# A change to a kernel

A Trainium2 kernel in raw Bass. Each change is traced through the code before it is run; then its result is given, and at the end why.

## The inputs

From the reference program:

~~~python
D_MODEL = 1024
BATCH = 1
SEQ = 512
DEPTH = 2
GRID_W = 64
CTX_LEN = 256
N_MIXERS = 2
CHUNK_A = 128
D_A = 2 * D_MODEL
GROUPS_A = 8
RET_HEADS = 4
RET_DK = D_MODEL // RET_HEADS
RET_DV = 2 * RET_DK
RET_CHUNK = 128
QK_W = RET_HEADS * RET_DK
V_W = RET_HEADS * RET_DV
B_IN_W = 2 * QK_W + 3 * V_W
ROPE_BASE = 10000.0
D_FF = 4 * D_MODEL
LN_EPS = 1e-5
DN_ALPHA = (2 * DEPTH) ** 0.25
DN_BETA = (8 * DEPTH) ** -0.25
N_A_LAYERS = (DEPTH + 1) // 2
N_B_LAYERS = DEPTH // 2
kernel_name = 'hybrid_gmlp_retention_deepnorm_dit'
_drawn_inputs = setup_inputs
def setup_inputs(seed: int = 0) -> dict:
    key = jax.random.key(seed)
    ks = jax.random.split(key, 26)
    f32 = jnp.float32
    def nrm(k, shape, scale=1.0):
        return jax.random.normal(k, shape, f32) * scale
    h_idx = jnp.arange(RET_HEADS, dtype=f32)
    decay_base = -(5.0 + h_idx) * jnp.log(2.0)
    return {
        'x': nrm(ks[0], (BATCH, SEQ, D_MODEL)),
        'c': nrm(ks[1], (BATCH, D_MODEL)),
        'ctx': nrm(ks[2], (BATCH, CTX_LEN, D_MODEL)),
        'c_ctx': nrm(ks[3], (D_MODEL,)),
        'ada_w': nrm(ks[4], (DEPTH, D_MODEL, 6 * D_MODEL), D_MODEL ** -0.5),
        'ada_b': nrm(ks[5], (DEPTH, 6 * D_MODEL), 0.02),
        'ln1_g': 1.0 + nrm(ks[6], (DEPTH, D_MODEL), 0.02),
        'ln1_b': nrm(ks[7], (DEPTH, D_MODEL), 0.02),
        'ln2_g': 1.0 + nrm(ks[8], (DEPTH, D_MODEL), 0.02),
        'ln2_b': nrm(ks[9], (DEPTH, D_MODEL), 0.02),
        'ffn_w1': nrm(ks[10], (DEPTH, D_MODEL, D_FF), D_MODEL ** -0.5),
        'ffn_w2': nrm(ks[11], (DEPTH, D_FF, D_MODEL), D_FF ** -0.5 * DN_BETA),
        'a_w_in': nrm(ks[12], (N_A_LAYERS, D_MODEL, 2 * D_A), D_MODEL ** -0.5),
        'a_b_in': nrm(ks[13], (N_A_LAYERS, 2 * D_A), 0.02),
        'a_ln_g': 1.0 + nrm(ks[14], (N_A_LAYERS, D_A), 0.02),
        'a_ln_b': nrm(ks[15], (N_A_LAYERS, D_A), 0.02),
        'a_w_s': nrm(ks[16], (N_A_LAYERS, GROUPS_A, CHUNK_A, CHUNK_A), CHUNK_A ** -0.5),
        'a_b_s': 1.0 + nrm(ks[17], (N_A_LAYERS, GROUPS_A, CHUNK_A), 0.02),
        'a_w_out': nrm(ks[18], (N_A_LAYERS, D_A, D_MODEL), D_A ** -0.5 * DN_BETA),
        'b_w_in': nrm(ks[19], (N_B_LAYERS, D_MODEL, B_IN_W), D_MODEL ** -0.5),
        'b_decay': jnp.broadcast_to(decay_base, (N_B_LAYERS, 2, RET_HEADS)) + nrm(ks[20], (N_B_LAYERS, 2, RET_HEADS), 0.05),
        'b_w_out': nrm(ks[21], (N_B_LAYERS, V_W, D_MODEL), V_W ** -0.5 * DN_BETA),
    }
def setup_inputs(seed=0):
    import zlib
    import numpy as np
    out = dict(_drawn_inputs(seed))
    spreads = {}
    factors = {'a_b_in': 8.0, 'a_ln_g': 8.0, 'a_ln_b': 8.0, 'a_b_s': 8.0}
    for name, (base, spread) in spreads.items():
        noise = np.random.default_rng([zlib.crc32(name.encode()), seed]).standard_normal(out[name].shape)
        drawn = base * np.exp(spread * noise) if base else spread * noise
        out[name] = jnp.asarray(drawn.astype(out[name].dtype))
    for name, factor in factors.items():
        out[name] = (out[name] * factor).astype(out[name].dtype)
    return out
~~~

## The kernel

This version passes the check below. Parts that the changes do not touch are left out, as marked.

~~~python
import math
from contextlib import ExitStack
import concourse.bass as bass
from concourse import mybir
F32 = mybir.dt.float32
F32R = mybir.dt.float32r
ACT = mybir.ActivationFunctionType
ALU = mybir.AluOpType
P = 128
D = 1024
KC = D // P
LAT, CTX = 4, 2
TILES0 = LAT + CTX
TOK0 = TILES0 * P
TOKL = LAT * P
# ... lines 16 to 20 left out
CH = 4
PIECES_A = 2048 // 512
PIECES_F = 4096 // 512
UNIT = 1024
RAW, SPL = 4, 2
SLOTS_M0, SLOTS_M1 = 8, 4
WIDE_M0, WIDE_M1 = 1024, 6 * D // (4096 // 512)
def _down(tiles, unit):
    out = []
    for half in range(2):
# ... lines 31 to 44 stand in the diff
    return [(f"rows{group}", rows, "A") if n == KC - 1 else (f"mod{group}.{n}", None, None) for n in units]
def _tokens(name, tiles, unit):
    return [(f"unit{unit + q}", None, None) for q in range(3)] + [(f"{name}{t}", t, {"v": "D"}.get(name, "A"))
# ... lines 48 to 64 stand in the diff
_V0 += _mod(2, range(4, 8), 6) + [(f"v{t}", t, "D") for t in range(3, 6)] + [("cols2", 7, "D")]
_V = [("unit0", None, None)] + _mod(0, range(2)) + [("unit1", None, None)] + _mod(0, range(2, 4))
_V += [("unit2", None, None)] + _mod(0, range(4, 8), 6) + [(f"v{t}", t, "D") for t in range(6)] + [("cols0", 7, "D")]
_GMLP = []
# ... lines 69 to 71 left out
_FFN0 = _UP0[0] + _mod(0, range(3)) + _UP0[1] + _mod(0, range(3, 6)) + _UP0[2] + _mod(0, range(6, 8), 4) + _UP0[3]
_FFN0 += [("cols0", 5, "D")]
_FFN1 = [(f"up{c}.0", 4 + c, "A") for c in range(CH)]
_HEAD = [("q0", 4, "D"), ("q1", 5, "D"), ("k0", 6, "D"), ("kc0", 2, "D"), ("k1", 7, "D"), ("kc1", 3, "D")]
# ... lines 76 to 80 left out
PHASES = [
    ("v0", 1, _V0, dict(units=4, stage=2 * KC, full=2 * KC, mods=3)),
# ... lines 83 to 101 stand in the diff
ORDER = [p[0] for p in PHASES]
TRIPS = {p[0]: p[1] for p in PHASES}
STEPS = {p[0]: p[2] for p in PHASES}
PER = {}
for _n, _t, _s, _k in PHASES:
    PER[_n] = dict(step=len(_s), A=sum(s[2] == "A" for s in _s), D=sum(s[2] == "D" for s in _s), units=0, mods=0,
                   stage=0, full=0, add=0)
    PER[_n].update(_k)
BASE = {}
_sum = dict.fromkeys(PER["v"], 0)
for _n in ORDER:
    BASE[_n] = dict(_sum)
# ... lines 114 to 116 left out
def count(kind, phase, i, j):
    return i * PER[phase][kind] + (BASE[phase][kind] + j + 1)
def before(kind, phase, i=0):
    return i * PER[phase][kind] + BASE[phase][kind]
def step_of(phase, i, label):
    return count("step", phase, i, [s[0] for s in STEPS[phase]].index(label))
def drained(phase, i, label):
    steps = STEPS[phase]
    at = [s[0] for s in steps].index(label)
    who = steps[at][2]
    mine = [s[0] for s in steps if s[2] == who]
    if phase in ("heads", "headz"):
        for order in (("kc0", "kc1", "k0", "k1"), ("y2", "ob0")):
            if label in order:
                first = min(mine.index(x) for x in order)
                return who, count(who, phase, i, first + order.index(label))
    return who, count(who, phase, i, mine.index(label))
# ... lines 134 to 137 left out
    at = [s[0] for s in steps].index(label)
    bank = steps[at][1]
# ... lines 140 to 155 left out
def build(nc, w_units, mod0_units, mod1_units, xT_d, x_d, ctx_d, cols_d, cvec_d, wsT_d, bs_d, bv_d, ln_d, decay_d, dist_d, rope_d,
          small_d, out_d):
    keep = ExitStack()
    with keep:
# ... lines 160 to 163 left out
        hT_hi = sb("hT_hi", [P, KC, TOK0], F32R)
        hT_lo = sb("hT_lo", [P, KC, TOK0], F32R)
# ... lines 166 to 170 left out
        stage = sb("stage", [P, 2, 512])
        rbuf = sb("rbuf", [P, 2, 512])
# ... lines 173 to 201 left out
        act_hi0 = sb("act_hi0", [P, CH, TOK0], F32R, layer0)
        act_lo0 = sb("act_lo0", [P, CH, TOK0], F32R, layer0)
# ... lines 204 to 214 left out
        xw0_hi = sb("xw0_hi", [P, 3, UNIT], F32R, in_ffn0)
        xw0_lo = sb("xw0_lo", [P, 3, UNIT], F32R, in_ffn0)
# ... lines 217 to 226 left out
        act_hi1 = pa_hi[:, 0:CH * 512].rearrange("p (c t) -> p c t", c=CH)
        act_lo1 = pa_lo[:, 0:CH * 512].rearrange("p (c t) -> p c t", c=CH)
# ... lines 229 to 243 left out
        xw1_hi = sb("xw1_hi", [P, 3, UNIT], F32R, layer1)
        xw1_lo = sb("xw1_lo", [P, 3, UNIT], F32R, layer1)
        layer1.close()
        bank = [keep.enter_context(nc.psum_tensor(f"bank{b}", [P, 512], F32)) for b in range(8)]
# ... lines 248 to 260 left out
        lo_done = sem("lo_done")
        pe_step = sem("pe_step")
        act_drain = sem("act_drain")
        dve_drain = sem("dve_drain")
        stage_full = sem("stage_full")
        stage_hi = sem("stage_hi")
        stage_lo = sem("stage_lo")
# ... lines 268 to 270 left out
        rows_out = sem("rows_out")
# ... lines 272 to 299 left out
        COLS = {"ln0a": (colS, colB), "ln0b": (colS, colB), "ln1a": (colS1, colB1)}
# ... lines 301 to 306 left out
            return gate_lat if t < LAT else gate_ctx
# ... lines 308 to 319 stand in the diff
            return before("mods", phase, i) + (g - (BASE["ffn0"]["mods"] if phase in ("ffn0", "ffn0z") else 0))
# ... lines 321 to 335 left out
        UNIT_END = {
# ... lines 337 to 341 left out
            "heads": ["q0", "q1", "kc0", "kc1", "unit4", "unit5", "unit6", f"v{TILES0 - 1}", "unit8", "unit9",
                      "unit10", f"gf{LAT - 1}", "unit12", "unit13", "unit14", f"gb{LAT - 1}", "unit16",
                      f"down0.{LAT - 1}", "unit18", f"down1.{LAT - 1}"],
# ... lines 345 to 350 stand in the diff
            def weights(u, i=0, per=0):
                if u >= RAW:
                    sp.wait_ge(lo_done, i * per + (u - RAW + 1))
                sp.dma_start(raw[:, u % RAW, :], w_units[i * per + u]).then_inc(w_in[u % RAW], 16)
# ... lines 355 to 364 left out
            def store_gate(r, layer, part, groups):
                for v in range(groups):
                    sp.dma_start(rows_d[r, v, :].rearrange("(j p) -> p j", p=P),
                                 modc[:, layer, 8 * part:8 * part + 8, v], allow_slow_non_contiguous=True)                        .then_inc(rows_out, 16)
# ... lines 369 to 399 left out
            for k in range(4):
                weights(4 + k)
                for n in (2 * k, 2 * k + 1):
# ... lines 403 to 408 stand in the diff
                    for n in (2 * k, 2 * k + 1):
# ... lines 410 to 413 left out
            sp.wait_ge(pe_step, step_of("v", 2, "rows0"))
            sp.dma_start(wsT[:, :, :], wsT_d).then_inc(const_in, 16)
# ... lines 416 to 424 stand in the diff
                    weights(at + RAW + k, i, 8)
            at = BASE["ffn0"]["units"]
            for u in range(at - RAW, at):
                weights(u)
            sp.wait_ge(pe_step, step_of("gmlpz", 0, "s3.1"))
            load_lnbc(lnbc0, 0)
            for n in range(SLOTS_M1):
# ... lines 432 to 437 stand in the diff
                for k in range(8):
# ... lines 439 to 452 left out
            sp.wait_ge(dve_drain, drained("ffn0z", 0, f"down1.{LAT - 1}")[1])
            load_gate(2, 1)
            def weights_from(first, n):
                with nc.sync.Fori(0, n // RAW) as i:
                    for k in range(RAW):
# ... lines 458 to 464 stand in the diff
            weights(at)
            weights(at + 1)
            sp.wait_ge(dve_drain, drained("headz", 0, "down1.0")[1])
# ... lines 468 to 481 left out
        def _(pe):
            def free(phase, i, label):
                for who, value in occupants(phase, i, label):
                    pe.wait_ge(DRAIN[who], value)
            def mm3(out, s_hi, s_lo, m_hi, m_lo, first, last):
                nc.tensor.matmul(out, s_hi, m_hi, start=first, stop=False)
                nc.tensor.matmul(out, s_hi, m_lo, start=False, stop=False)
                return nc.tensor.matmul(out, s_lo, m_hi, start=False, stop=last)
# ... lines 490 to 526 left out
            def down(phase, i, k0, tiles, a_hi, a_lo, ready, late=None):
                for half in range(2):
                    for q in range(2):
# ... lines 530 to 532 left out
                        def part(t, kks):
                            for kk in kks:
                                c = 2 * q + kk
                                if half == 0:
                                    ready(c, t)
                                if c == 0:
                                    free(phase, i, f"down{half}.{t}")
                                tt = slice(t * P, (t + 1) * P)
                                n = slice(kk * 512, (kk + 1) * 512)
                                last = mm3(bank[t][:, :], a_hi[:, c, tt], a_lo[:, c, tt], hi[:, n],
                                           lo[:, n], c == 0, c == CH - 1)
                            return last
# ... lines 545 to 560 left out
                        elif half == 0 and q == 1:
                            for t in range(tiles):
                                part(t, [0])
                            for t in range(tiles):
                                part(t, [1]).then_inc(pe_step, 1)
                        else:
                            for t in range(tiles):
                                last = part(t, [0, 1])
                                if q == 1:
# ... lines 570 to 576 stand in the diff
                    k = k0 + 2 * half + q
                    if k not in seen:
                        seen.add(k)
                        pe.wait_ge(lo_done, before("units", phase) + (k + 1))
                    hi, lo = halves_of(phase, k)
# ... lines 582 to 601 left out
                for n, t in enumerate(order):
                    if t >= LAT:
# ... lines 604 to 613 stand in the diff
            def mods(phase, i, g, units, rows):
# ... lines 615 to 636 left out
            def ln(phase, g, kcs):
                t0, t1 = LN_GROUPS[phase][g]
                if g == 0:
                    pe.wait_ge(xn_ready, XN_BASE[phase] + (t1 - t0))
                else:
# ... lines 642 to 648 stand in the diff
                                                   res(t)[:, kc * P:(kc + 1) * P], ident[:, :])
                    last.then_inc(pe_step, 1)
# ... lines 651 to 661 left out
            def part(g, units):
                return lambda: mods("v0", 0, g, units, 6)
# ... lines 664 to 669 left out
                def part(units):
                    return lambda: mods("v", i, 0, units, 6)
# ... lines 672 to 679 left out
            for p in range(PIECES_A):
# ... lines 681 to 693 left out
                def ready(c, t):
                    if t in (0, 3):
                        pe.wait_ge(stage_lo, count("stage", phase, i, 2 * c + t // 3))
# ... lines 697 to 704 stand in the diff
                    feature_unit(phase, p, c, [(f"up{c}.0", 0, HALF0), (f"up{c}.1", HALF0, TOK0)],
# ... lines 706 to 709 left out
                def ready(c, t):
                    if t in (0, 3):
                        pe.wait_ge(stage_lo, count("stage", phase, p, 2 * c + t // 3))
# ... lines 713 to 724 stand in the diff
                             ln_between("ln0b") if fresh else None)
# ... lines 726 to 750 left out
                def transpose_y(t):
                    free(phase, h, f"y{t}")
                    pe.wait_ge(y_step, n * 8 + (LAT + LAT - t))
                    for j in range(CH):
                        last = nc.tensor.transpose(bank[4 + t][:, j * P:(j + 1) * P], y[:, t, j * P:(j + 1) * P],
                                                   ident[:, :])
                    last.then_inc(pe_step, 1)
# ... lines 758 to 770 left out
                def ready(c, t):
                    if c is None:
                        transpose_y(0)
                    if c == 0:
                        pe.wait_ge(*named(drained(phase, h, f"y{t}")))
# ... lines 776 to 804 stand in the diff
                for c in range(2 if first else 0, CH):
                    feature_unit(phase, p, c, [(f"up{c}.0", 0, TOKL)])
# ... lines 807 to 818 stand in the diff
        def _(act):
            def split_hi(phase, i, k, used):
                if isinstance(i, int) and count("units", phase, i, k) > TOTAL["units"]:
                    return
                s, value = unit_in(phase, i, k)
                act.wait_ge(w_in[s], value)
                if used is not None:
                    act.wait_ge(pe_step, used)
                nc.scalar.activation(halves_of(phase, k)[0], raw[:, s, :], ACT.Copy).then_inc(hi_done, 1)
            def stage_split(phase, i, j, out, width):
                q = BASE[phase]["stage"] + j
                src = stage[:, q % 2, 0:width]
                if len(out.shape) == 3:
                    src = src.rearrange("p (a b) -> p a b", a=out.shape[1])
                nc.scalar.activation(out, src, ACT.Copy).then_inc(stage_hi, 1)
            def used_unit(phase, i, k):
                return step_of(phase, i, UNIT_END[phase][k])
            def mod_rows(phase, i, g, out, b, used):
                act.wait_ge(pe_step, step_of(phase, i, f"rows{g}"))
# ... lines 838 to 847 stand in the diff
            def ln(phase, last_phase, next_phase):
                for n, t in enumerate(LN_ORDER[phase][:LN_ACT[phase]]):
# ... lines 850 to 859 stand in the diff
                    v, w = (0 if t0 < LAT else 1), (t1 - t0) * P
                    for kc in range(0, KC, 2):
# ... lines 862 to 868 stand in the diff
                                             bias=shift[:, kc, v:v + 1], scale=scale[:, kc, v:v + 1])\
                            .then_inc(act_drain, 1)
                        b, at = ln_at(phase, g, odd)
# ... lines 872 to 878 stand in the diff
            act.wait_ge(cvec_in, 16)
# ... lines 880 to 924 left out
            for p in range(PIECES_A):
                phase, i = ("gmlp", p) if p < PIECES_A - 1 else ("gmlpz", 0)
                begin = before("step", phase, i)
                for c in range(CH):
# ... lines 929 to 936 left out
                    for g in range(2):
                        j = 2 * c + g
                        act.wait_ge(stage_full, count("full", phase, i, j))
# ... lines 940 to 942 left out
                else:
# ... lines 944 to 957 stand in the diff
                        j = groups * c + g
                        q = BASE[phase]["stage"] + j
                        act.wait_ge(pe_step, step_of(phase, i, f"up{c}.{g}"))
                        act.wait_ge(stage_full, before("full", phase, i) + (j - 1))
                        b = bank[6 + g] if groups == 2 else bank[4 + c]
                        nc.scalar.activation(rbuf[:, q % 2, 0:width], b[:, 0:width], ACT.Relu).then_inc(act_drain, 1)
                    for g in range(groups):
                        j = groups * c + g
                        act.wait_ge(stage_full, count("full", phase, i, j))
# ... lines 967 to 973 stand in the diff
                ffn("ffn0", p, 2, HALF0, act_hi0)
# ... lines 975 to 977 left out
            def head(phase, i, h):
# ... lines 979 to 1028 left out
                if phase == "heads":
                    split_hi(phase, i, 17, used_unit(phase, i, 15))
# ... lines 1031 to 1036 stand in the diff
                    nc.scalar.activation(gs[:, t, :], bank[t][:, :], ACT.Silu).then_inc(act_drain, 1)
                for t in reversed(range(LAT)):
                    act.wait_ge(pe_step, step_of(phase, i, f"y{t}"))
# ... lines 1040 to 1044 left out
                        split_hi(phase, i, k, used_unit(phase, i, k - 2))
            with nc.scalar.Fori(0, HEADS - 1) as h:
# ... lines 1047 to 1054 stand in the diff
        def _(dve):
            tt = nc.vector.tensor_tensor
            ts = nc.vector.tensor_scalar
            stt = nc.vector.scalar_tensor_tensor
            def f32(ap):
                return ap.bitcast(F32)
            def split_lo(phase, i, k):
                if isinstance(i, int) and count("units", phase, i, k) > TOTAL["units"]:
                    return
                dve.wait_ge(hi_done, count("units", phase, i, k))
                s, _ = unit_in(phase, i, k)
                hi, lo = halves_of(phase, k)
                tt(lo, raw[:, s, :], f32(hi), ALU.subtract).then_inc(lo_done, 1)
# ... lines 1068 to 1113 left out
            def normalise(phase, t, ready):
                dve.wait_ge(rstd_ready, BASE_STAT[phase] + t + 1)
                ts(res(t), res(t), mv[:, t, 0:1], rstd[:, t:t + 1], ALU.subtract, ALU.mult).then_inc(ready, 1)
            def negative_bias(phase, n):
                if n < LN_ACT[phase]:
                    t = LN_ORDER[phase][n]
# ... lines 1120 to 1147 stand in the diff
                e = BASE[phase]["add"] + half * tiles + t
                dve.wait_ge(pe_step, step_of(phase, i, f"down{half}.{t}"))
                if not (isinstance(i, int) and e + i * PER[phase]["add"] < 2):
                    dve.wait_ge(res_added, count("add", phase, i, half * tiles + t) - 2)
# ... lines 1152 to 1176 left out
            def second_half(phase, n, ln_phase):
                t = LN_ORDER[ln_phase][n]
                dve.wait_ge(res_added, before("add", phase) + 2 * n + 2)
                statistics([res(t)[:, 512:1024]], t, BASE_STAT[ln_phase] + n, 1)
            def normalise(ln_phase, n):
# ... lines 1182 to 1202 stand in the diff
                order = LN_ORDER["ln1b"]
# ... lines 1204 to 1207 left out
                def shift(t, c):
# ... lines 1209 to 1317 left out
            for p in range(PIECES_A):
# ... lines 1319 to 1344 left out
                    down(phase, i, CH, TILES0, lambda: normalise_v(p + 1))
# ... lines 1346 to 1359 stand in the diff
                        j = groups * c + g
                        q = BASE[phase]["stage"] + j
                        st = stage_slot(phase, i, j, width)
                        dve.wait_ge(act_drain, drained(phase, i, f"up{c}.{g}")[1])
# ... lines 1364 to 1368 left out
                if phase == "ffn0":
# ... lines 1370 to 1376 stand in the diff
            dve.wait_ge(gate_in, 64)
            with nc.vector.Fori(0, PIECES_F - 1) as p:
                ffn("ffn0", p, 2, HALF0, act_hi0, act_lo0, TILES0)
            dve.wait_ge(dve_drain, before("D", "ffn0z"))
# ... lines 1381 to 1389 stand in the diff
            dve.wait_ge(dec_in, 32)
            dve.wait_ge(lg_dve, 6)
            def head(phase, i, h):
                def rotate(r, a, b, scale, j, at_q):
                    t1, t2 = bank[a[1]][:, :], bank[b[1]][:, :]
# ... lines 1395 to 1459 left out
                split_lo(phase, i, 17)
# ... lines 1461 to 1466 stand in the diff
                       f32(act_hi1[:, :, t * P:(t + 1) * P]), ALU.subtract).then_inc(dve_drain, 1)
# ... lines 1468 to 1485 left out
                if phase == "heads":
                    down(phase, i, 16, LAT)
                    split_lo(phase, i, 21)
# ... lines 1489 to 1499 stand in the diff
        @block.gpsimd
        def _(pool):
# ... lines 1502 to 1513 left out
                    pool.wait_ge(res_added, count("add", phase, i, j) - 2 * tiles)
                r = res(t)[:, half * 512:(half + 1) * 512]
                gt(r, r, gy[:, e % 2, :], ALU.add).then_inc(res_added, 1)
            def add(phase, i, tiles):
                for half in range(2):
                    for t in range(tiles):
                        add_one(phase, i, half, t, tiles)
# ... lines 1521 to 1534 left out
            def ln(phase, k, lnbc, tiles):
                pool.wait_ge(lnbc_scaled, k + 1)
                pool.wait_ge(stage_lo, before("stage", phase) + 2 * KC)
                for t in range(tiles):
                    for h in range(2):
                        c = slice(h * 512, (h + 1) * 512)
                        gt(res(t)[:, c], res(t)[:, c], lnbc[:, 0, c], ALU.mult).then_inc(res_mul, 1)
                        pool.wait_ge(res_mul, 2 * (BASE_RES[phase] - TILES0 + t) + h + 1)
                        last = gt(res(t)[:, c], res(t)[:, c], lnbc[:, 1, c], ALU.add)
                    last.then_inc(res_base, 1)
# ... lines 1545 to 1573 left out
            pool.wait_ge(y_step, 8 * HEADS)
# ... lines 1575 to 1581 stand in the diff
    import numpy as _np
# ... lines 1583 to 1652 left out
~~~

## The check

Each version is built for the chip and then run in the instruction-level simulator with its race detector on. The run must end, and the outputs must be finite and agree with the reference within bounds. A version can fail by a data race, a semaphore race, a deadlock, NaN or inf, wrong values, a read of memory that it has not written, or a refusal by the build. The simulator fills memory that was never written with NaN and refuses most reads of bytes that still belong to an earlier tile. The race detector takes semaphore waits and drains, with what follows from them, as order. Queue order serves between TensorE's matmuls and transposes, except in the row-tile case below; on another engine it does not order a compute instruction's write after an earlier compute instruction's read, whatever the distance. It also counts as data races, when nothing orders them, two engines on one PSUM bank and 32-partition quadrant, reads included; two matmuls from different row tiles of one tiling mode into one bank and quadrant; and two Pool instructions in which different Q7 cores both read or both write the same 16 partitions, the cores being counted from each operand's start partition. A wait on an engine's compute instruction covers its earlier compute instructions. Most reads of SBUF or PSUM bytes last written under another tensor's name are refused, padding included.

## Change 1, to the kernel above

~~~diff
--- before.py
+++ after.py
@@ -31,14 +31,19 @@
         out.append((f"unit{unit + 2 * half}", None, None))
         out += [(f"down{half}.{t}", t, "D") for t in range(tiles)]
     return out
-def _blocks(order, unit, half1, swept):
+def _blocks(order, unit, half1, swept, phase=None):
     out = []
+    early = [(f"ln0.{kc}", ln_at(phase, 0, kc)[0], "AD"[kc]) for kc in range(2)] if phase else []
     for n, t in enumerate(order):
         if n == swept:
             out.append((f"unit{unit}", None, None))
+        if t == order[-1] and len(order) > LAT:
+            out += early
         out.append((f"down0.{t}", t if t < LAT else half1[t] - 1, "D"))
         if t == order[-1]:
             out.append((f"unit{unit + 2}", None, None))
+            if len(order) == LAT:
+                out += early
         out.append((f"down1.{t}", half1[t], "D"))
     return out
 def _mod(group, units, rows=None):
@@ -48,17 +53,21 @@
                                                                   for t in range(tiles)]
 LN_GROUPS = {"ln0a": [(0, LAT), (LAT, TILES0)], "ln0b": [(0, LAT), (LAT, TILES0)], "ln1a": [(2, LAT), (0, 2)]}
 LN_ORDER = {"ln0a": list(range(TILES0)), "ln0b": list(range(TILES0)), "ln1a": [3, 2, 1, 0], "ln1b": [0, 1, 2, 3]}
-LN_ACT = {"ln0a": 4, "ln0b": 4, "ln1a": 3}
+LN_ACT = {"ln0a": 4, "ln0b": 4, "ln1a": 2}
+LAST_OF = {"ln0a": "gmlpz", "ln0b": "ffn0z", "ln1a": "headz"}
 LN_BANKS = {"ln0a": ([4, 5, 2, 3], [0, 1, 4, 5]), "ln0b": ([6, 7, 2, 3], [0, 1, 6, 7]),
             "ln1a": ([1, 2, 3, 7], [0, 6, 1, 2])}
 HALF1 = {"gmlpz": {0: 4, 1: 5, 2: 4, 3: 5, 4: 3, 5: 1}, "ffn0z": {0: 4, 1: 5, 2: 4, 3: 5, 4: 3, 5: 1},
          "headz": {3: 7, 2: 6, 1: 7, 0: 6}, "ffn1z": {0: 4, 1: 5, 2: 6, 3: 7}}
+def ln_in(phase, g, kc):
+    return LAST_OF[phase] if g == 0 and kc < 2 else phase
 def ln_at(phase, g, kc):
     t0, t1 = LN_GROUPS[phase][g]
     banks = LN_BANKS[phase][g]
     return (banks[kc % 4], 0) if t1 - t0 == 4 else (banks[kc // 2], kc % 2 * 2 * P)
 def _ln(phase):
-    return [(f"ln{g}.{kc}", ln_at(phase, g, kc)[0], "AD"[kc % 2]) for g in range(2) for kc in range(KC)]
+    return [(f"ln{g}.{kc}", ln_at(phase, g, kc)[0], "AD"[kc % 2]) for g in range(2) for kc in range(KC)
+            if (g, kc) not in ((0, 0), (0, 1))]
 _V0 = _mod(0, range(8), 6) + [("cols0", 7, "D")]
 _V0 += _mod(1, range(4)) + [("unit0", None, None)] + _mod(1, range(4, 8), 6) + [("cols1", 7, "D")]
 _V0 += [("unit1", None, None), ("unit2", None, None)] + _mod(2, range(4)) + [(f"v{t}", t, "D") for t in range(3)]
@@ -83,19 +92,20 @@
     ("v", 3, _V, dict(units=4, mods=1)),
     ("rowsum", 1, [("rs0", 4, "A"), ("rs1", 5, "A")], {}),
     ("gmlp", PIECES_A - 1, _GMLP + _down(TILES0, 4), dict(units=8, stage=2 * CH, full=2 * CH, add=2 * TILES0)),
-    ("gmlpz", 1, _GMLP + _blocks(LN_ORDER["ln0a"], 4, HALF1["gmlpz"], TILES0 - 1),
+    ("gmlpz", 1, _GMLP + _blocks(LN_ORDER["ln0a"], 4, HALF1["gmlpz"], TILES0 - 1, "ln0a"),
      dict(units=8, stage=2 * CH, full=2 * CH, add=2 * TILES0)),
     ("ln0a", 1, _ln("ln0a"), dict(stage=2 * KC)),
     ("ffn0", PIECES_F - 1, _FFN0 + _down(TILES0, 4), dict(units=8, stage=2 * CH, full=2 * CH, add=2 * TILES0,
                                                          mods=1)),
-    ("ffn0z", 1, _FFN0 + _blocks(LN_ORDER["ln0b"], 4, HALF1["ffn0z"], TILES0 - 1),
+    ("ffn0z", 1, _FFN0 + _blocks(LN_ORDER["ln0b"], 4, HALF1["ffn0z"], TILES0 - 1, "ln0b"),
      dict(units=8, stage=2 * CH, full=2 * CH, add=2 * TILES0, mods=1)),
     ("ln0b", 1, _ln("ln0b"), dict(stage=2 * KC)),
     ("heads", HEADS - 1, _HEAD + _down(LAT, 16), dict(units=20, stage=18, full=16, add=2 * LAT)),
-    ("headz", 1, _HEAD + _blocks(LN_ORDER["ln1a"], 16, HALF1["headz"], 1),
+    ("headz", 1, _HEAD + _blocks(LN_ORDER["ln1a"], 16, HALF1["headz"], 1, "ln1a"),
      dict(units=20, stage=18, full=16, add=2 * LAT)),
     ("ln1a", 1, _ln("ln1a"), dict(stage=2 * KC)),
-    ("ffn1", PIECES_F - 1, _FFN1 + _down(LAT, 4), dict(units=8, stage=CH, full=CH, add=2 * LAT)),
+    ("ffn1a", 1, _FFN1 + _down(LAT, 4), dict(units=8, stage=CH, full=CH, add=2 * LAT)),
+    ("ffn1", PIECES_F - 2, _FFN1 + _down(LAT, 4), dict(units=8, stage=CH, full=CH, add=2 * LAT)),
     ("ffn1z", 1, _FFN1 + _blocks(LN_ORDER["ln1b"], 4, HALF1["ffn1z"], 0), dict(units=8, stage=CH, full=CH, add=2 * LAT)),
     ("ln1b", 1, [], {}),
 ]
@@ -308,12 +318,14 @@
         def unit_in(phase, i, k):
             u = BASE[phase]["units"] + k
             return u % RAW, 16 * (u // RAW + 1) + i * (16 * PER[phase]["units"] // RAW)
-        XW = {"gmlpz": (xw0_hi, xw0_lo), "ffn0z": (xw0_hi, xw0_lo), "headz": (xw1_hi, xw1_lo), "ffn1z": (xw1_hi, xw1_lo)}
+        XW = {"gmlpz": (xw0_hi, xw0_lo), "ffn0z": (xw0_hi, xw0_lo), "headz": (xw1_hi, xw1_lo),
+              "ffn1a": (xw1_hi, xw1_lo), "ffn1z": (xw1_hi, xw1_lo)}
+        LAST = ("gmlpz", "ffn0z", "headz", "ffn1z")
         def halves_of(phase, k):
-            n = k - (PER[phase]["units"] - 3)
-            if phase in XW and 0 <= n < 3:
+            n = k - (2 if phase == "ffn1a" else PER[phase]["units"] - 3)
+            if phase in XW and 0 <= n < (2 if phase == "ffn1a" else 3):
                 return [x[:, n, :] for x in XW[phase]]
-            s = (BASE[phase]["units"] + k) % SPL
+            s = (BASE[phase]["units"] + k + sum(ORDER.index(z) < ORDER.index(phase) for z in LAST)) % SPL
             return w_hi[:, s, :], w_lo[:, s, :]
         MOD_UNITS = {0: (mod0, mod0_in, SLOTS_M0, WIDE_M0), 1: (mod1, mod1_in, SLOTS_M1, WIDE_M1)}
         def groups_before(phase, i, g):
@@ -345,6 +357,7 @@
         }
         for p, z in (("gmlp", "gmlpz"), ("ffn0", "ffn0z"), ("heads", "headz"), ("ffn1", "ffn1z")):
             UNIT_END[z] = UNIT_END[p][:-3]
+        UNIT_END["ffn1a"] = UNIT_END["ffn1"]
         block = keep.enter_context(nc.Block())
         @block.sync
         def _(sp):
@@ -403,6 +416,8 @@
                     mods0(3 * KC + n, mod_done("v0", 0, 2, n))
             sp.dma_start(res_lat[:, :, :], x_d.rearrange("(t p) d -> p t d", p=P)).then_inc(res_in, 16)
             sp.dma_start(res_ctx[:, :, :], ctx_d.rearrange("(t p) d -> p t d", p=P)).then_inc(res_in, 16)
+            sp.wait_ge(dve_drain, drained("v0", 0, "cols2")[1])
+            store_gate(0, 0, 2, 2)
             with nc.sync.Fori(0, 2) as i:
                 for k in range(4):
                     weights(8 + k, i, 4)
@@ -416,9 +431,8 @@
             sp.dma_start(bs[:, :, :], bs_d.partition_broadcast(P).rearrange("p (a b) -> p a b", a=8))\
                .then_inc(const_in, 16)
             sp.wait_ge(dve_drain, drained("v", 2, "cols0")[1])
-            store_gate(0, 0, 2, 2)
             store_gate(1, 0, 5, 2)
-            sp.wait_ge(rows_out, 64)
+            sp.wait_ge(rows_out, 32)
             load_gate(0, 2)
             with nc.sync.Fori(0, PIECES_A - 1) as i:
                 for k in range(8):
@@ -432,6 +446,7 @@
                 mods1(n)
                 weights(at + n)
             at += RAW
+            sp.wait_ge(rows_out, 64)
             sp.wait_ge(dve_drain, drained("gmlpz", 0, f"down1.{TILES0 - 1}")[1])
             load_gate(1, 2)
             def piece(phase, i, p, units):
@@ -458,7 +473,7 @@
                         weights(first + k, i, RAW)
                 for k in range(n // RAW * RAW, n):
                     weights(first + k)
-            at = BASE["ffn1"]["units"] + 2
+            at = BASE["ffn1a"]["units"] + 2
             weights_from(BASE["heads"]["units"] + RAW, at - BASE["heads"]["units"] - RAW)
             sp.wait_ge(pe_step, step_of("headz", 0, "ob0"))
             load_lnbc(lnbc1, 4)
@@ -570,7 +585,7 @@
                                     last.then_inc(pe_step, 1)
                             if q == 0:
                                 last.then_inc(pe_step, 1)
-            def down_blocks(phase, k0, order, a_hi, a_lo, ready, late=None):
+            def down_blocks(phase, k0, order, a_hi, a_lo, ready, ln_phase=None, late=None):
                 banks = dict((x[0], x[1]) for x in STEPS[phase])
                 seen = set()
                 def part(t, half, q):
@@ -604,10 +619,14 @@
                         last = part(t, 0, 0)
                         if t == order[-1]:
                             last.then_inc(pe_step, 1)
+                    if t == order[-1] and t >= LAT:
+                        ln(ln_phase, 0, (0, 1))
                     part(t, 0, 1).then_inc(pe_step, 1)
                     last = part(t, 1, 0)
                     if t == order[-1]:
                         last.then_inc(pe_step, 1)
+                        if t < LAT and ln_phase:
+                            ln(ln_phase, 0, (0, 1))
                     part(t, 1, 1).then_inc(pe_step, 1)
                     if late and n == 0:
                         part(final, 0, 0).then_inc(pe_step, 1)
@@ -642,7 +661,7 @@
                     pe.wait_ge(xn_ready, XN_BASE[phase] + LN_ACT[phase])
                     pe.wait_ge(xn_last, XL_BASE[phase] + len(LN_ORDER[phase]) - LN_ACT[phase])
                 for kc in kcs:
-                    free(phase, 0, f"ln{g}.{kc}")
+                    free(ln_in(phase, g, kc), 0, f"ln{g}.{kc}")
                     b, at = ln_at(phase, g, kc)
                     for t in range(t0, t1):
                         last = nc.tensor.transpose(bank[b][:, at + (t - t0) * P:at + (t - t0 + 1) * P],
@@ -697,8 +716,8 @@
                 if phase == "gmlp":
                     down(phase, i, CH, TILES0, act_hi0, act_lo0, ready)
                 else:
-                    down_blocks(phase, CH, LN_ORDER["ln0a"], act_hi0, act_lo0, ready)
-            ln("ln0a", 0, range(4))
+                    down_blocks(phase, CH, LN_ORDER["ln0a"], act_hi0, act_lo0, ready, "ln0a")
+            ln("ln0a", 0, range(2, 4))
             def ffn0(phase, p, first=False):
                 for c in range(CH):
                     fresh = first and c == 0
@@ -713,12 +732,12 @@
                 if phase == "ffn0":
                     down(phase, p, CH, TILES0, act_hi0, act_lo0, ready)
                 else:
-                    down_blocks(phase, CH, LN_ORDER["ln0b"], act_hi0, act_lo0, ready)
+                    down_blocks(phase, CH, LN_ORDER["ln0b"], act_hi0, act_lo0, ready, "ln0b")
             ffn0("ffn0", 0, True)
             with nc.tensor.Fori(1, PIECES_F - 1) as p:
                 ffn0("ffn0", p)
             ffn0("ffn0z", 0)
-            ln("ln0b", 0, range(4))
+            ln("ln0b", 0, range(2, 4))
             def head(phase, h, n):
                 fresh = n == 0
                 feature_unit(phase, h, 0, [("q0", 0, TOKL)], ("ln0b", TOKL) if fresh else None,
@@ -776,29 +795,31 @@
                 if phase == "heads":
                     down(phase, h, 16, LAT, act_hi1, act_lo1, ready, (3, 2, 1, 0))
                 else:
-                    down_blocks(phase, 16, LN_ORDER["ln1a"], act_hi1, act_lo1, ready, lambda: transpose_y(0))
+                    down_blocks(phase, 16, LN_ORDER["ln1a"], act_hi1, act_lo1, ready, "ln1a", lambda: transpose_y(0))
             for h in range(HEADS - 1):
                 head("heads", h, h)
             head("headz", 0, HEADS - 1)
-            ln("ln1a", 0, range(KC))
+            ln("ln1a", 0, range(2, KC))
             def first_units():
+                def part(g, k, kc):
+                    a, b = (x * P for x in LN_GROUPS["ln1a"][g])
+                    pe.wait_ge(stage_lo, before("stage", "ln1a") + KC * g + kc + 1)
+                    c = slice(kc * P, (kc + 1) * P)
+                    hi, lo = halves_of("ffn1a", k)
+                    return mm3(bank[4 + k][:, a:b], hi[:, c], lo[:, c], hT_hi[:, kc, a:b], hT_lo[:, kc, a:b],
+                               g == kc == 0, g == 1 and kc == KC - 1)
                 for k in range(2):
-                    pe.wait_ge(lo_done, before("units", "ffn1") + (k + 1))
-                for g, (t0, t1) in enumerate(LN_GROUPS["ln1a"]):
-                    a, b = t0 * P, t1 * P
+                    pe.wait_ge(lo_done, before("units", "ffn1a") + (k + 1))
+                    free("ffn1a", 0, f"up{k}.0")
+                for kc in range(KC):
+                    if kc == 4:
+                        ln("ln1a", 1, range(KC))
+                    part(0, 0, kc)
+                    part(0, 1, kc)
+                for k in range(2):
                     for kc in range(KC):
-                        if (g, kc) == (0, 4):
-                            ln("ln1a", 1, range(KC))
-                        pe.wait_ge(stage_lo, before("stage", "ln1a") + KC * g + kc + 1)
-                        c = slice(kc * P, (kc + 1) * P)
-                        for k in range(2):
-                            if g == kc == 0:
-                                free("ffn1", 0, f"up{k}.0")
-                            hi, lo = halves_of("ffn1", k)
-                            last = mm3(bank[4 + k][:, a:b], hi[:, c], lo[:, c], hT_hi[:, kc, a:b], hT_lo[:, kc, a:b],
-                                       g == kc == 0, g == 1 and kc == KC - 1)
-                            if (g, kc) == (1, KC - 1):
-                                last.then_inc(pe_step, 1)
+                        last = part(1, k, kc)
+                    last.then_inc(pe_step, 1)
             def ffn1(phase, p, first=False):
                 if first:
                     first_units()
@@ -807,12 +828,12 @@
                 def ready(c, t):
                     if t == 0:
                         pe.wait_ge(stage_lo, count("stage", phase, p, c))
-                if phase == "ffn1":
+                if phase != "ffn1z":
                     down(phase, p, CH, LAT, act_hi1, act_lo1, ready)
                 else:
                     down_blocks(phase, CH, LN_ORDER["ln1b"], act_hi1, act_lo1, ready)
-            ffn1("ffn1", 0, True)
-            with nc.tensor.Fori(1, PIECES_F - 1) as p:
+            ffn1("ffn1a", 0, True)
+            with nc.tensor.Fori(0, PIECES_F - 2) as p:
                 ffn1("ffn1", p)
             ffn1("ffn1z", 0)
         @block.scalar
@@ -838,10 +859,6 @@
                 if used is not None:
                     act.wait_ge(pe_step, used)
                 nc.scalar.activation(out, bank[b][:, 0:out.shape[1]], ACT.Copy).then_inc(act_drain, 1)
-            def next_splits(phase, next_phase):
-                k0 = PER[phase]["units"] - 4
-                split_hi(next_phase, 0, 0, used_unit(phase, 0, k0))
-                split_hi(next_phase, 0, 1, used_unit(phase, 0, k0 - 1))
             def scale_lnbc(k, lnbc):
                 act.wait_ge(lnbc_in, 32 * (k + 1))
                 nc.scalar.activation(lnbc[:, :, :], lnbc[:, :, :], ACT.Copy, scale=ALPHA).then_inc(lnbc_scaled, 1)
@@ -850,10 +867,8 @@
                     act.wait_ge(nbias_ready, NB_BASE[phase] + n + 1)
                     nc.scalar.activation(res(t), res(t), ACT.Identity, bias=nbias[:, n:n + 1], scale=rstd[:, t:t + 1])\
                         .then_inc(xn_ready, 1)
-                    if last_phase == "headz" and n == 0:
-                        next_splits(last_phase, next_phase)
-                if last_phase != "headz":
-                    next_splits(last_phase, next_phase)
+                    if n == (0 if last_phase == "headz" else LN_ACT[phase] - 1):
+                        split_hi(next_phase, 0, 1, used_unit(last_phase, 0, PER[last_phase]["units"] - 4))
                 act.wait_ge(col_ready, COL_READY[phase])
                 scale, shift = COLS[phase]
                 for g, (t0, t1) in enumerate(LN_GROUPS[phase]):
@@ -862,7 +877,7 @@
                         m = (KC * g + kc) // 2
                         q = BASE[phase]["stage"] + 2 * m
                         odd = kc + 1
-                        act.wait_ge(pe_step, step_of(phase, 0, f"ln{g}.{odd}"))
+                        act.wait_ge(pe_step, step_of(ln_in(phase, g, odd), 0, f"ln{g}.{odd}"))
                         act.wait_ge(stage_lo, q - 3 if m >= 2 else BASE[phase]["stage"])
                         b, at = ln_at(phase, g, kc)
                         nc.scalar.activation(stage[:, m % 2, 0:w], bank[b][:, at:at + w], ACT.Identity,
@@ -872,7 +887,7 @@
                         nc.scalar.activation(hT_hi[:, odd, t0 * P:t1 * P], bank[b][:, at:at + w], ACT.Identity,
                                              bias=shift[:, odd, v:v + 1], scale=scale[:, odd, v:v + 1])\
                             .then_inc(stage_hi, 1)
-                        act.wait_ge(act_drain, drained(phase, 0, f"ln{g}.{kc}")[1])
+                        act.wait_ge(act_drain, drained(ln_in(phase, g, kc), 0, f"ln{g}.{kc}")[1])
                         nc.scalar.activation(hT_hi[:, kc, t0 * P:t1 * P], stage[:, m % 2, 0:w], ACT.Copy)\
                             .then_inc(stage_hi, 1)
                 act.wait_ge(stage_lo, BASE[phase]["stage"] + 2 * KC)
@@ -944,14 +959,18 @@
                     act.wait_ge(gm_step, CH * PIECES_A)
                     for k in range(CH + 1, 2 * CH):
                         split_hi(phase, i, k, step_of(phase, i, "s3.1"))
+                    split_hi("ffn0", 0, 0, used_unit(phase, i, CH - 1))
             scale_lnbc(0, lnbc0)
             ln("ln0a", "gmlpz", "ffn0")
             def ffn(phase, i, groups, width, a_hi):
                 begin = before("step", phase, i)
                 for c in range(CH):
-                    if c:
+                    if phase == "ffn1a" and c == 0:
+                        split_hi(phase, i, 2, step_of("headz", 0, "down0.0"))
+                        split_hi(phase, i, 3, step_of("headz", 0, "unit18"))
+                    elif c and not (phase == "ffn1a" and c < 3):
                         split_hi(phase, i, c + 1, used_unit(phase, i, c - 1))
-                    if c == CH - 1 and phase in XW:
+                    if c == CH - 1 and phase in LAST:
                         for k in range(CH + 1, 2 * CH):
                             split_hi(phase, i, k, None)
                     for g in range(groups):
@@ -967,7 +986,9 @@
                         stage_split(phase, i, j, a_hi[:, c, g * width:(g + 1) * width], width)
                     if phase.startswith("ffn0") and c == 2:
                         mod_rows(phase, i, 0, rows1[:, :], 4, begin)
-                if phase not in XW:
+                if phase == "ffn0z":
+                    split_hi("heads", 0, 0, used_unit(phase, i, CH - 1))
+                if phase not in LAST:
                     down_splits(phase, i, CH)
                     split_hi(phase, i, 2 * CH + 1, used_unit(phase, i, 2 * CH - 1))
             with nc.scalar.Fori(0, PIECES_F - 1) as p:
@@ -1031,6 +1052,7 @@
                 else:
                     for k in range(17, 20):
                         split_hi(phase, i, k, None)
+                    split_hi("ffn1a", 0, 0, used_unit(phase, i, 15))
                 for t in range(LAT):
                     act.wait_ge(pe_step, step_of(phase, i, f"gb{t}"))
                     act.wait_ge(*[dve_drain, drained(phase, i, f"of{t}")[1]])
@@ -1047,8 +1069,9 @@
                 head("heads", h, h)
             head("headz", 0, HEADS - 1)
             scale_lnbc(2, lnbc1)
-            ln("ln1a", "headz", "ffn1")
-            with nc.scalar.Fori(0, PIECES_F - 1) as p:
+            ln("ln1a", "headz", "ffn1a")
+            ffn("ffn1a", 0, 1, TOKL, act_hi1)
+            with nc.scalar.Fori(0, PIECES_F - 2) as p:
                 ffn("ffn1", p, 1, TOKL, act_hi1)
             ffn("ffn1z", 0, 1, TOKL, act_hi1)
         @block.vector
@@ -1120,28 +1143,33 @@
                     dve.wait_ge(rstd_ready, BASE_STAT[phase] + n + 1)
                     ts(nbias[:, n:n + 1], mv[:, t, 0:1], rstd[:, t:t + 1], -1.0, ALU.mult, ALU.mult)\
                         .then_inc(nbias_ready, 1)
+            def ln_pair(phase, g, kc):
+                scale, shift = COLS[phase]
+                t0, t1 = LN_GROUPS[phase][g]
+                v, w = (0 if t0 < LAT else 1), (t1 - t0) * P
+                j, odd = KC * g + kc, kc + 1
+                q = BASE[phase]["stage"] + j
+                m = j // 2
+                part = rbuf[:, m % 2, 0:w]
+                hi = f32(hT_hi[:, odd, t0 * P:t1 * P])
+                dve.wait_ge(stage_hi, count("stage", phase, 0, j))
+                dve.wait_ge(stage_lo, q - 2 if m >= 2 else BASE[phase]["stage"])
+                b, at = ln_at(phase, g, odd)
+                stt(part, bank[b][:, at:at + w], scale[:, odd, v:v + 1], hi, ALU.mult, ALU.subtract)\
+                    .then_inc(dve_drain, 1)
+                dve.wait_ge(stage_hi, count("stage", phase, 0, j + 1))
+                src = stage[:, m % 2, 0:w]
+                tt(hT_lo[:, kc, t0 * P:t1 * P], src, f32(hT_hi[:, kc, t0 * P:t1 * P]), ALU.subtract)\
+                    .then_inc(stage_lo, 1)
+                dve.wait_ge(dve_drain, drained(ln_in(phase, g, odd), 0, f"ln{g}.{odd}")[1])
+                ts(hT_lo[:, odd, t0 * P:t1 * P], part, shift[:, odd, v:v + 1], None, ALU.add)\
+                    .then_inc(stage_lo, 1)
             def ln_split(phase, behind):
-                scale, shift = COLS[phase]
-                for g, (t0, t1) in enumerate(LN_GROUPS[phase]):
-                    v, w = (0 if t0 < LAT else 1), (t1 - t0) * P
+                for g in range(2):
                     for kc in range(0, KC, 2):
-                        j, odd = KC * g + kc, kc + 1
-                        q = BASE[phase]["stage"] + j
-                        m = j // 2
-                        part = rbuf[:, m % 2, 0:w]
-                        hi = f32(hT_hi[:, odd, t0 * P:t1 * P])
-                        dve.wait_ge(stage_hi, count("stage", phase, 0, j))
-                        dve.wait_ge(stage_lo, q - 2 if m >= 2 else BASE[phase]["stage"])
-                        b, at = ln_at(phase, g, odd)
-                        stt(part, bank[b][:, at:at + w], scale[:, odd, v:v + 1], hi, ALU.mult, ALU.subtract)\
-                            .then_inc(dve_drain, 1)
-                        dve.wait_ge(stage_hi, count("stage", phase, 0, j + 1))
-                        src = stage[:, m % 2, 0:w]
-                        tt(hT_lo[:, kc, t0 * P:t1 * P], src, f32(hT_hi[:, kc, t0 * P:t1 * P]), ALU.subtract)\
-                            .then_inc(stage_lo, 1)
-                        dve.wait_ge(dve_drain, drained(phase, 0, f"ln{g}.{odd}")[1])
-                        ts(hT_lo[:, odd, t0 * P:t1 * P], part, shift[:, odd, v:v + 1], None, ALU.add)\
-                            .then_inc(stage_lo, 1)
+                        m = (KC * g + kc) // 2
+                        if m:
+                            ln_pair(phase, g, kc)
                         if m in behind:
                             behind[m]()
             def drain(phase, i, half, t, tiles):
@@ -1182,21 +1210,23 @@
                 t = LN_ORDER[ln_phase][n]
                 dve.wait_ge(rstd_ready, BASE_STAT[ln_phase] + n + 1)
                 ts(res(t), res(t), mv[:, t, 0:1], rstd[:, t:t + 1], ALU.subtract, ALU.mult).then_inc(xn_last, 1)
-            def down_blocks(phase, ln_phase, before_last, next_phase):
+            def down_blocks(phase, ln_phase):
                 order = LN_ORDER[ln_phase]
                 drain_block(phase, 0, order)
                 drain_block(phase, 1, order)
                 for n in range(1, len(order)):
                     first_half(phase, n - 1, order)
+                    if order[n] == TILES0 - 1:
+                        ln_pair(ln_phase, 0, 0)
                     drain_block(phase, 2 * n, order)
                     second_half(phase, n - 1, ln_phase)
                     negative_bias(ln_phase, n - 1)
-                    if n == before_last:
-                        split_lo(next_phase, 0, 0)
-                        if phase == "headz":
-                            split_lo(next_phase, 0, 1)
+                    if phase == "headz" and n == 1:
+                        split_lo("ffn1a", 0, 1)
                     if n - 1 >= LN_ACT[ln_phase]:
                         normalise(ln_phase, n - 1)
+                    if phase == "headz" and n == LAT - 1:
+                        ln_pair(ln_phase, 0, 0)
                     drain_block(phase, 2 * n + 1, order)
                 first_half(phase, len(order) - 1, order)
             def final_blocks(phase):
@@ -1346,14 +1376,18 @@
                 else:
                     for k in range(CH + 1, 2 * CH):
                         split_lo(phase, i, k)
-                    down_blocks(phase, "ln0a", TILES0 - 1, "ffn0")
-            ln_split("ln0a", {0: lambda: second_half("gmlpz", 5, "ln0a"), 1: lambda: normalise("ln0a", 5),
+                    split_lo("ffn0", 0, 0)
+                    down_blocks(phase, "ln0a")
+            ln_split("ln0a", {1: lambda: second_half("gmlpz", 5, "ln0a"), 2: lambda: normalise("ln0a", 5),
                               3: lambda: split_lo("ffn0", 0, 1)})
             def ffn(phase, i, groups, width, a_hi, a_lo, tiles):
                 for c in range(CH):
-                    if c:
+                    if phase == "ffn1a" and c == 0:
+                        split_lo(phase, i, 2)
+                        split_lo(phase, i, 3)
+                    elif c and not (phase == "ffn1a" and c < 3):
                         split_lo(phase, i, c + 1)
-                    if c == CH - 1 and phase in XW:
+                    if c == CH - 1 and phase in LAST:
                         for k in range(CH + 1, 2 * CH):
                             split_lo(phase, i, k)
                     for g in range(groups):
@@ -1370,7 +1404,9 @@
                     mod_columns(phase, i, 0, 5, 3, *mods_of(i, 1, i * 6, 6))
                 if phase == "ffn0z":
                     mod_columns(phase, i, 0, 5, 3, *mods_of(i, 1, 6 * (PIECES_F - 1), 6))
-                if phase not in XW:
+                if phase == "ffn0z":
+                    split_lo("heads", 0, 0)
+                if phase not in LAST:
                     down(phase, i, CH, tiles)
                     split_lo(phase, i, 2 * CH + 1)
             dve.wait_ge(act_drain, before("A", "ffn0"))
@@ -1381,9 +1417,9 @@
             columns("ln0b", 1, 0, 1, 2)
             columns("ln1a", 1, 3, 4, 4)
             ffn("ffn0z", 0, 2, HALF0, act_hi0, act_lo0, TILES0)
-            down_blocks("ffn0z", "ln0b", TILES0 - 1, "heads")
-            ln_split("ln0b", {0: lambda: second_half("ffn0z", 5, "ln0b"), 1: lambda: normalise("ln0b", 5),
-                              2: lambda: split_lo("heads", 0, 1)})
+            down_blocks("ffn0z", "ln0b")
+            ln_split("ln0b", {1: lambda: second_half("ffn0z", 5, "ln0b"), 2: lambda: normalise("ln0b", 5),
+                              3: lambda: split_lo("heads", 0, 1)})
             dve.wait_ge(act_drain, before("A", "heads"))
             dve.wait_ge(gate_in, 80)
             dve.wait_ge(rope_in, 16)
@@ -1461,6 +1497,7 @@
                 if phase == "headz":
                     split_lo(phase, i, 18)
                     split_lo(phase, i, 19)
+                    split_lo("ffn1a", 0, 0)
                 def y_low(t):
                     dve.wait_ge(psum_hi, h * 10 + (TILES0 + LAT - t))
                     tt(act_lo1[:, :, t * P:(t + 1) * P], bank[4 + t][:, :].rearrange("p (a b) -> p a b", a=CH),
@@ -1489,11 +1526,12 @@
             with nc.vector.Fori(0, HEADS - 1) as h:
                 head("heads", h, h)
             head("headz", 0, HEADS - 1)
-            down_blocks("headz", "ln1a", 2, "ffn1")
+            down_blocks("headz", "ln1a")
             ln_split("ln1a", {0: lambda: second_half("headz", 3, "ln1a"), 1: lambda: normalise("ln1a", 3)})
-            dve.wait_ge(act_drain, before("A", "ffn1"))
+            dve.wait_ge(act_drain, before("A", "ffn1a"))
             dve.wait_ge(gate_in, 96)
-            with nc.vector.Fori(0, PIECES_F - 1) as p:
+            ffn("ffn1a", 0, 1, TOKL, act_hi1, act_lo1, LAT)
+            with nc.vector.Fori(0, PIECES_F - 2) as p:
                 ffn("ffn1", p, 1, TOKL, act_hi1, act_lo1, LAT)
             ffn("ffn1z", 0, 1, TOKL, act_hi1, act_lo1, LAT)
             final_blocks("ffn1z")
@@ -1575,7 +1613,8 @@
             add_blocks("headz", "ln1a", 2 * LAT)
             ln("ln1a", 2, lnbc1, LAT)
             pool.wait_ge(res_base, BASE_RES["ln1b"])
-            with nc.gpsimd.Fori(0, PIECES_F - 1) as p:
+            add("ffn1a", 0, LAT)
+            with nc.gpsimd.Fori(0, PIECES_F - 2) as p:
                 add("ffn1", p, LAT)
             add_blocks("ffn1z", "ln1b", 2 * LAT - 1)
 def kernel(**inputs):
~~~

### Trace

1. Hunks, in order:
   - Tables: `_blocks` gains `phase` and places ln0.0 and ln0.1 inside the last block. `LN_ACT["ln1a"]` goes from 3 to 2. `LAST_OF`, `ln_in` and a shorter `_ln` appear. `ffn1` splits into `ffn1a` (1 trip) and `ffn1` (`PIECES_F - 2` = 6 trips).
   - `halves_of`: xw1 also serves `ffn1a` units 2 and 3. The w_hi/w_lo parity is shifted by the `LAST` phases passed.
   - SP: `store_gate(0, 0, 2, 2)` moves ahead of phase v. The `rows_out` wait before `load_gate(0, 2)` falls from 64 to 32, and a 64 wait is added before `load_gate(1, 2)`.
   - PE: `ln(...,0,(0,1))` is called in `down_blocks`, and `first_units` is reordered.
   - ACT: `next_splits` is removed. Splits move earlier and name `ffn1a`.
   - DVE: `ln_pair` is factored out. Pair 0 and the next phase's unit-0 split move earlier.
   - Pool: `add("ffn1a", 0, LAT)` is added, with 6 loop trips.

2. Step order in gmlpz. For the last tile, t = 5, the table gives unit4, then early ln0.0 and ln0.1, then down0.5, unit6, down1.5. On PE, `part(t, 0, 0)` increments for unit4, `ln(ln_phase, 0, (0, 1))` increments twice, and then `part(t, 0, 1)`, `part(t, 1, 0)` and `part(t, 1, 1)` increment. The two orders match. For headz (four tiles) the table puts early after unit18, and PE calls ln after `part(t, 1, 0)`, so they match there too.

3. Can the early ln deadlock? PE needs `xn_ready` raised by 4, for tiles 0 to 3 on ACT. Each needs `nbias_ready`, which DVE raises at n = 1 to 4. DVE reaches `ln_pair(ln_phase, 0, 0)` only at `order[n] == TILES0 - 1`, n = 5, so all four have gone out. ACT then drains ln0.0 from bank 4 after ln0.1's step. DVE's stt on bank 5 waits on `stage_hi`. Before the transposes, bank 4 was held by down1.2 and bank 5 by down1.3. DVE drains those at n = 2 and n = 3. No cycle shows.

4. Headz: ln1a group 0 is tiles 2 and 3, which are entries 0 and 1 of order 3, 2, 1, 0. `LN_ACT` = 2 has ACT normalise both. DVE gives their nbias at n = 1 and 2, and its `ln_pair` comes at n = 3 after down0.0's drain and before down1.0's. PE issues the pair between those matmul parts. Dve_drain order is down0.0, ln0.1, down1.0, which is the table's order. The cycle question closes.

5. Do weight halves collide? `ffn1a` k = 2 takes xw1 slot 0, which held headz unit 17. ACT waits for step down0.0, whose second part is unit 17's final use. k = 3 takes slot 1, headz unit 18, and waits for step unit18. k = 4 at c = 3 reuses unit 0's parity and waits for unit 2's end, which is later in PE order. `hi_done` counts stay in unit order: headz 17, 18, 19, then `ffn1a` 0, then 1 in `ln`, then 2 and 3 in `ffn`. DVE's `split_lo` calls follow the same sequence. Nothing collides.

6. `first_units`: bank 4 takes unit 0 and bank 5 takes unit 1. For group 0, tokens 256 to 512 start with `g == kc == 0`. Group 1 writes columns 0 to 256 of the same bank without a start. Its bits were cleared by the group's first matmul, so group 1's first write overwrites. The flags are the same as before. Unit 0 then finishes before unit 1, one increment each, matching up0.0 then up1.0.

7. The SP change, with numbers. `store_gate` has `for v in range(groups)` and each DMA ends `.then_inc(rows_out, 16)`. With groups = 2 each call adds 32.
   - Call r = 0 is now issued after `drained("v0", 0, "cols2")`, contributing 32.
   - Then comes the v loop of weights, wsT and bs.
   - Then `drained("v", 2, "cols0")`, then `store_gate(1, 0, 5, 2)`, contributing another 32.
   - Immediately after, `sp.wait_ge(rows_out, 32)` and `load_gate(0, 2)`.

   Previously the wait was 64, the sum of all four DMAs, so no subset could satisfy it.

8. Can 32 be met by the wrong stores? When the wait executes, up to four DMAs are outstanding: two writing `rows_d[0]` and two writing `rows_d[1]`. Two from r = 1 alone reach 32, as does one from each call, or partial counts from all four. The question is whether something earlier proves the r = 0 pair complete. The printed lines between the calls wait on `pe_step` for "rows0" and on `dve_drain` for cols0, plus `lo_done` in `weights`. Those follow modulation and weight DMAs, not the stores. No printed `rows_out` wait lies between the two calls. Part of that stretch is left out, but its printed neighbours only load constants and weights.

9. Does queue order rescue it? All four stores leave SP. The Trainium skill's page on DMA bandwidth and descriptors states that completion is not FIFO per issuing engine, and that two DMAs in flight sharing a semaphore let a wait for the first pass on the second's increments. So the long gap in time orders nothing. The 32 wait can be met by different increments, and `load_gate(0, 2)` may then read `rows_d[0]` with its stores not ordered before it.

10. Is the moved store's source ready? cols2 of v0 drains the DVE columns of modulation group 2, and part 2 of `modc` is what the call reads. Its write is covered by the `dve_drain` wait. The later 64 wait before `load_gate(1, 2)` is the total of all four, so it has only one meaning. Only the 32 wait is ambiguous.

11. Remaining places. Pool adds run 1 + 6 trips plus ffn1z, 8 pieces in all, agreeing with PE, ACT and DVE. `UNIT_END["ffn1a"]` is defined. The SP loop bound `at` moves to `ffn1a` units + 2, the same unit number as before.

12. Forecast: the tables, banks and weight slots close. The `rows_out` wait at 32 does not: it is issued with four increments of 16 possibly in flight, any two of which meet it. That is present on every schedule, because no ordering separates the calls. It is met at the wait itself, ahead of the unordered DRAM read that it would allow. A semaphore race is expected.

Verdict before the run: it fails with a semaphore race (chance of passing: 10 in 100).

### Result

The version passed the check. It also gave the right result on a Trainium2 chip.

## Why change 1 passed

A near version deadlocked:

~~~text
DeadlockException: Deadlock detected!
simulate(): machine quiescent with 20 timeline(s) still parked — deadlock:
  Core 0: DVE waits for ACT, ACT waits for DVE.
  The program has branches, so an instruction said to be still to come may never run.
  Core 0: DVE is stuck at I-12311 (TensorTensor, kernel.py:1090): hi_done (Sem128) is 193 and must be >= 194. ACT I-9716 (Activation, kernel.py:848) would add 1, but 
~~~

From that version to this one:

~~~diff
--- before.py
+++ after.py
@@ -1221,7 +1221,7 @@
                     drain_block(phase, 2 * n, order)
                     second_half(phase, n - 1, ln_phase)
+                    negative_bias(ln_phase, n - 1)
                     if phase == "headz" and n == 1:
                         split_lo("ffn1a", 0, 1)
-                    negative_bias(ln_phase, n - 1)
                     if n - 1 >= LN_ACT[ln_phase]:
                         normalise(ln_phase, n - 1)
~~~

The easiest break is the exchange between DVE and ACT over `ffn1a` unit 1. In headz at n = 1, DVE's `split_lo("ffn1a", 0, 1)` waits for `hi_done` to reach `count("units", ...)`. With four heads, headz ends at 192 units, so unit 1 needs 194, the number in the message.

ACT raises it in `ln`, where `if n == (0 if last_phase == "headz" else LN_ACT[phase] - 1):` places `split_hi(next_phase, 0, 1, ...)` after the activation of entry n = 0, which is tile 3 in `LN_ORDER["ln1a"]`. That activation waits for `nbias_ready` at `NB_BASE[phase] + n + 1`, raised by DVE's `negative_bias(ln_phase, 0)`, also at n = 1. In the near version this call stood after `split_lo`: DVE parked with `hi_done` at 193, ACT likely at the `nbias_ready` wait. Here `negative_bias` comes first, so ACT normalises, splits and releases DVE. The code decides this, and the message confirms the cycle.

The `rows_out` wait at 32 also holds. Units 12 to 15 are issued on SP after `store_gate(0, 0, 2, 2)`, and trip 2's cols0 follows their use. The Trainium skill's DMA page says that a semaphore increment lands after every earlier write of its SDMA engine. If those loads use all 16 engines (likely; their source shape is not printed), the first 32 has landed before `store_gate(1, 0, 5, 2)`. Whether the detector reasons this way is not shown.

The trace in hindsight. Step 8 went wrong: "Those follow modulation and weight DMAs, not the stores." It assumed that a wait on later DMAs proves nothing about earlier ones. The printed `weights(8 + k, i, 4)` loop loads units 12 to 15 after the first stores, and `drained("v", 2, "cols0")` comes after they are consumed.

Step 9 used half of the DMA page: completion is not FIFO per issuing engine, but each increment is strongly ordered behind that engine's earlier writes. The page's danger in relying on a later DMA is one that runs on few engines; its danger of a shared semaphore needs both DMAs in flight, which the wait on units 12 to 15 excludes if those loads use all 16. Step 8's "up to four DMAs are outstanding", step 10's "Only the 32 wait is ambiguous" and step 12's "present on every schedule" fail with it.

The place that really could deadlock was visited by no step. Steps 3 and 4 tested the cycle only at `ln_pair`. Step 5 compared the order of `split_hi` with that of `split_lo`, without asking what ACT must receive from DVE before `split_hi` of unit 1. The adjacent lines `negative_bias(ln_phase, n - 1)` and `split_lo("ffn1a", 0, 1)` showed it.

To carry over. When a split is moved into a block where two engines feed each other, check that everything the producer awaits from the consumer is issued before the consumer's wait. Before calling a shared DMA semaphore ambiguous, check whether the issuer has already waited on work that needs later DMAs of the same queue on all the same SDMA engines.
